# A change to a kernel

A Trainium2 kernel in Tile. Each change is traced through the code before it is run; then its result is given, and at the end why.

## The inputs

From the reference program:

~~~python
D_MODEL = 1024
BATCH = 1
SEQ = 256
DEPTH = 2
MEM_LEN = 256
MLA_HEADS = 8
MLA_NOPE = 64
MLA_ROPE = 32
MLA_V = 64
MLA_Q_RANK = 384
MLA_KV_RANK = 256
ROPE_BASE = 10000.0
NSA_HEADS = 8
NSA_KV_HEADS = 2
NSA_GROUP = NSA_HEADS // NSA_KV_HEADS
NSA_DH = 64
CMP_STRIDE = 16
CMP_BLOCK = 2 * CMP_STRIDE
CMP_HIDDEN = 128
SEL_BLOCK = 64
N_SEL = 16
WINDOW = 512
FORCED_SCORE = 1e4
XA_HEADS = 4
XA_DH = D_MODEL // XA_HEADS
D_FF = 2816
CONV_W = 3
QB = 128
DEEPNORM_ALPHA = (2.0 * DEPTH) ** 0.25
DEEPNORM_BETA = (8.0 * DEPTH) ** -0.25
LN_EPS = 1e-5
RMS_EPS = 1e-6
NEG = -1e30
IN_SPLITS = (
    MLA_Q_RANK,
    MLA_KV_RANK,
    MLA_ROPE,
    NSA_HEADS * NSA_DH,
    NSA_KV_HEADS * NSA_DH,
    NSA_KV_HEADS * NSA_DH,
    NSA_KV_HEADS * NSA_DH,
    NSA_KV_HEADS * NSA_DH,
    NSA_KV_HEADS * NSA_DH,
    NSA_KV_HEADS * NSA_DH,
    NSA_HEADS * 3,
)
IN_COLS = sum(IN_SPLITS)
MIX_WIDTH = MLA_HEADS * MLA_V + NSA_HEADS * NSA_DH
~~~

The reference program's inputs, by name, type and shape:

~~~text
x: float32 [1, 256, 1024]
mem: float32 [1, 256, 1024]
ln_in_g: float32 [1024]
ln_in_b: float32 [1024]
ln_mem_g: float32 [1024]
ln_mem_b: float32 [1024]
w_in: float32 [2, 1024, 1976]
mla_cq_g: float32 [2, 384]
mla_w_uq: float32 [2, 384, 768]
mla_ckv_g: float32 [2, 256]
mla_w_ukv: float32 [2, 256, 1024]
nsa_pe_k: float32 [2, 32, 64]
nsa_w1_k: float32 [2, 2048, 128]
nsa_b1_k: float32 [2, 128]
nsa_w2_k: float32 [2, 128, 64]
nsa_pe_v: float32 [2, 32, 64]
nsa_w1_v: float32 [2, 2048, 128]
nsa_b1_v: float32 [2, 128]
nsa_w2_v: float32 [2, 128, 64]
w_out: float32 [2, 1024, 1024]
ln1_g: float32 [2, 1024]
ln1_b: float32 [2, 1024]
xa_wq: float32 [2, 1024, 1024]
xa_wkv: float32 [2, 1024, 2048]
xa_wo: float32 [2, 1024, 1024]
ln2_g: float32 [2, 1024]
ln2_b: float32 [2, 1024]
ffn_w_up: float32 [2, 1024, 5632]
ffn_conv_w: float32 [2, 3, 5632]
ffn_conv_b: float32 [2, 5632]
ffn_w_down: float32 [2, 2816, 1024]
ln3_g: float32 [2, 1024]
ln3_b: float32 [2, 1024]
~~~

## The kernel

This version passes the check below. Parts that the changes do not touch are left out, as marked.

~~~python
import math
from contextlib import ExitStack
import numpy as np
import concourse.bass as bass
import concourse.tile as tile
from concourse import mybir
from concourse._compat import with_exitstack
F32 = mybir.dt.float32
F32R = mybir.dt.float32r
BF16 = mybir.dt.bfloat16
AF = mybir.ActivationFunctionType
ALU = mybir.AluOpType
AX = mybir.AxisListType
PSUM = bass.MemoryType.PSUM
P = 128
D = 1024
S = 256
DEPTH = 2
NT = S // P
KD = D // P
QR = 384
KVR = 256
NOPE = 64
ROPE = 32
HM = 8
HN = 8
DH = 64
XH = 4
DFF = 2816
NF = DFF // P
NC = 15
ALPHA = (2.0 * DEPTH) ** 0.25
LN_EPS = 1e-5
RMS_EPS = 1e-6
BIG = 1e30
C_CQ, C_CKV, C_NQ, C_KC, C_KS, C_VS, C_KW, C_VW = 0, 384, 672, 1184, 1440, 1568, 1696, 1824
PAR = {}
# ... lines 38 to 44 left out
NPAR = _n
def consts():
    f = np.float32
    ident = np.eye(P, dtype=f)
    q = np.arange(P)[:, None]
    k = np.arange(S)[None, :]
    dist = (P + q - k).astype(f)
    neg = np.where(dist >= 0, -dist, -BIG).astype(f)
    tri = np.where(dist >= 0, 0.0, -BIG).astype(f)
    inv = (np.float32(10000.0) ** (-np.arange(0, ROPE, 2, dtype=f) / np.float32(ROPE))).astype(f)
    ang = np.arange(S, dtype=f)[:, None] * inv[None, :]
    cos, sin = np.cos(ang).astype(f), np.sin(ang).astype(f)
    cs = np.ones((P, S), f)
    cs[64:80], cs[80:96] = cos.T, cos.T
    cs[96:112], cs[112:128] = -sin.T, sin.T
    kcs = np.concatenate([cos, cos, -sin, sin], 1).reshape(NT, P, 64).transpose(1, 0, 2)
    slopes = (2.0 ** (-8.0 * np.arange(1, HN + 1) / HN)).astype(f)
    t = np.arange(S).reshape(NT, P).T[:, :, None, None]
    cend = (np.arange(16) * 16 + 31)[None, None, None, :]
    ok = (cend <= t) & (np.arange(16) < NC)
    ok = np.broadcast_to(ok, (P, NT, HN, 16))
    ctab = np.where(ok, -(slopes * 8.0)[None, None, :, None] * (t - cend), -BIG).astype(f)
    return {
        "c_ident": ident, "c_neg": neg, "c_tri": tri, "c_cs": cs, "c_kcs": np.ascontiguousarray(kcs),
        "c_ctab": np.ascontiguousarray(ctab), "c_cok": np.ascontiguousarray(ok.astype(f)),
    }
CFG = [
    {'attn': 'kc nq1 nq0 par k cmp v mem tab qk0 cq qk1 cps ckv cmt fill av0 qk2 av1 av2 ch qk3 kr mq2 mq0 fill mkv par2 mq1 mq3 av3 mqk2 mqk3 mqk0 mqk1 mav0 mav1 fill mav3 mav2', 'cross': 'q2 q3 q0 q1 qk2 qk3 qk0 v0 v2 v1 qk1 av2 av0 v3 av1 av3', 'ev': [[[0, 0], [1, 0]], [1, 1]], 'fill': 2, 'lnfill': 3, 'vord': (1, 0, 3, 2), 'xt': ('q1', 'k1', 'q0'), 'opt': {'B': 0, 'M': 1, 'C': 0, 'N00': 0, 'N01': 0, 'N10': 0, 'N11': 0, 'N20': 0, 'N21': 0, 'R0': 1, 'R1': 1, 'K': 0, 'H': 0, 'X0': 0, 'X1': 1}, 'lnact': {'in': [0, 1], 'mem': [1, 0], '1': [1, 1], '2': [0, 0], '3': [0, 1]}, 'last': 5, 'natural': 0, 'bank': {'acc0': 'a', 'acc1': 'a', 'fill': 'a', 'proj': 'a', 'pv': 'a', 'mpv': 'b', 'mlav': 'b', 'xpv': 'b', 'nat': 'a', 'lnt': 'b', 'par': 'a', 'projt': 'a', 'cmp': 'b', 'cmps': 'b', 'cmpt': 'a', 'pt': 'b', 'qk': 'b', 'cht': 'a', 'mla': 'a', 'mqk': 'b', 'xq': 'a', 'xqk': 'a', 'xpt': 'b', 'up': 'b'}},
    {'attn': 'kc nq1 nq0 k cmp v qk0 cps ckv cmt av0 qk1 qk2 cq av1 ch av2 qk3 kr mq0 mkv mq3 mq1 av3 mqk0 mq2 mqk1 mqk3 mav0 mav3 mqk2 mav1 mav2', 'cross': 'q0 q1 q2 q3 qk0 v0 v2 av0 v1 qk1 qk2 qk3 v3 av2 av3 av1', 'ev': [[[0, 0], [0, 0]], [1, 1]], 'fill': 2, 'lnfill': 2, 'vord': (0, 1, 2, 3), 'xt': ('q1', 'k1', 'q0'), 'opt': {'B': 0, 'M': 1, 'C': 0, 'N00': 0, 'N01': 0, 'N10': 0, 'N11': 0, 'N20': 0, 'N21': 0, 'R0': 0, 'R1': 0, 'K': 0, 'H': 0, 'X0': 1, 'X1': 1}, 'lnact': {'in': [1, 1], 'mem': [1, 1], '1': [1, 1], '2': [0, 0], '3': [0, 0]}, 'last': 5, 'natural': 1, 'bank': {'acc0': 'a', 'acc1': 'a', 'fill': 'a', 'proj': 'a', 'pv': 'a', 'mpv': 'b', 'mlav': 'b', 'xpv': 'a', 'nat': 'a', 'lnt': 'b', 'par': 'b', 'projt': 'a', 'cmp': 'b', 'cmps': 'b', 'cmpt': 'a', 'pt': 'b', 'qk': 'b', 'cht': 'a', 'mla': 'a', 'mqk': 'a', 'xq': 'b', 'xqk': 'b', 'xpt': 'b', 'up': 'b'}},
]
SIZES = (4, 6, 6)
BUFS = {"a": 4, "b": 4}
@with_exitstack
def trunk(ctx: ExitStack, tc: tile.TileContext, a: dict, out: bass.AP):
    nc = tc.nc
    V, A, G, T = nc.vector, nc.scalar, nc.gpsimd, nc.tensor
    const = ctx.enter_context(tc.tile_pool(name="const", bufs=1))
    wp = ctx.enter_context(tc.tile_pool(name="wp", bufs=1))
    big = ctx.enter_context(tc.tile_pool(name="big", bufs=1))
    tmp = ctx.enter_context(tc.tile_pool(name="tmp", bufs=2))
    st = ctx.enter_context(tc.tile_pool(name="st", bufs=4))
    ps_ = ctx.enter_context(tc.tile_pool(name="ps", bufs=2, space=PSUM))
    cfg = dict(CFG[0])
    def bank(kind):
        tag = cfg['bank'][kind]
        return ps_.tile([P, 512], F32, name=kind, tag=tag, bufs=BUFS[tag])
    def loadc(name, shape, dtype=F32):
        t = const.tile(shape, dtype, name=name, tag=name)
        nc.sync.dma_start(t, a[name])
        return t
    def bcast(vec, n):
        return bass.AP(tensor=vec.tensor, offset=vec.offset, ap=[[0, P], [1, n]])
    RAW, HL, PP = SIZES
    def piece(nk, n, segs, wn=None, cols=None):
        r = wp.tile([P, 1024], F32, name="raw", tag="raw", bufs=RAW)
        rv = r[:, :nk * n].rearrange("p (k n) -> p k n", k=nk)
        for krange, crange, src, *pr in segs:
            p0, p1 = pr[0] if pr else (0, P)
            nc.sync.dma_start(rv[p0:p1, krange[0]:krange[1], crange[0]:crange[1]], src)
        wn = wn or n
        h = wp.tile([P, 1024], F32R, name="hi", tag="hi", bufs=HL)
        lo = wp.tile([P, 1024], F32R, name="lo", tag="lo", bufs=HL)
        hv = h[:, :nk * wn].rearrange("p (k n) -> p k n", k=nk)
        lv = lo[:, :nk * wn].rearrange("p (k n) -> p k n", k=nk)
        for rs, ds in cols or [(lambda v: v, lambda v: v)]:
            x_, h_, l_ = rs(rv), ds(hv), ds(lv)
            A.activation(h_, x_, AF.Copy)
            V.tensor_tensor(l_, x_, h_.bitcast(F32), op=ALU.subtract)
        return hv, lv
    def wmat(w, cuts, ks=KD, cols=None, wn=None):
        n = sum(c1 - c0 for c0, c1 in cuts)
        per = max(1, 1024 // (wn or n))
        out_ = []
        for k0 in range(0, ks, per):
# ... lines 119 to 125 left out
            out_ += [(h[:, i], lo[:, i]) for i in range(k1 - k0)]
        return out_
    def scale_by(o, x, c, act):
        if act:
            A.activation(o, x, AF.Copy, scale=c)
        else:
            V.tensor_scalar(o, x, c, None, op0=ALU.mult)
    def copy_(o, x, act):
        if act:
            A.activation(o, x, AF.Copy)
        else:
            V.tensor_copy(o, x)
    def split(hl, x):
        A.activation(hl[0], x, AF.Copy)
        V.tensor_tensor(hl[1], x, hl[0].bitcast(F32), op=ALU.subtract)
    def mm_nat(o, xh_, xl_, t, ws):
        for k, (h, lo) in enumerate(ws):
            T.matmul(o, xh_[:, t, k], h, start=k == 0, stop=False)
            T.matmul(o, xh_[:, t, k], lo, start=False, stop=False)
            T.matmul(o, xl_[:, t, k], h, start=False, stop=k == len(ws) - 1)
    def mm_tr(o, xh_, xl_, ws, m0):
        ms = slice(m0, m0 + P)
        for k, (h, lo) in enumerate(ws):
            T.matmul(o, h[:, ms], xh_[:, :, k], start=k == 0, stop=False)
            T.matmul(o, h[:, ms], xl_[:, :, k], start=False, stop=False)
            T.matmul(o, lo[:, ms], xh_[:, :, k], start=False, stop=k == len(ws) - 1)
    xn = [big.tile([P, D], F32, name=f"x{t}", tag=f"x{t}") for t in range(NT)]
    nc.sync.dma_start(xn[0], a["x"][0, 0:P, :])
    def load_gb(g, b, tags=("vmla", "k0")):
        ts_ = []
        for v, tag in zip((g, b), tags):
            t = big.tile([P, D], F32, name="gb" + tag, tag=tag)
            nc.sync.dma_start(t, bcast(v, D))
            ts_.append(t)
        return ts_
    nc.sync.dma_start(xn[1], a["x"][0, P:2 * P, :])
    rows = big.tile([1, 2, D], F32, name="rows", tag="oTh")
    for i, v in enumerate(("ln_in_g", "ln_in_b")):
        nc.scalar.dma_start(rows[:, i], a[v].rearrange("(o d) -> o d", o=1))
    ident = loadc("c_ident", [P, P])
    ones = big.tile([P, 512], F32R, name="ones", tag="q0")
    V.memset(ones.bitcast(F32), 1.0)
    def warm(n, cols):
        pw = bank("lnt")
        for i in range(n):
            T.matmul(pw[:, 0:cols], ones[:, 0:P], ones[:, 0:cols], start=i == 0, stop=i == n - 1)
    mhalf = const.tile([P, 1], F32, name="mhalf", tag="mhalf")
    V.memset(mhalf, -0.5)
    def rsqrt(o, x):
        G.tensor_tensor(o, x, mhalf, op=ALU.pow)
    def layer_norm(y, gb, accs=None, act=False):
        mv = st.tile([P, 6], F32, name="mv", tag="mv")
        s6 = None if act else st.tile([P, 2, 6], F32, name="s6", tag="s6")
# ... lines 179 to 185 left out
        if act:
            jk = tmp.tile([P, D], BF16, name="jkn", tag="hs", bufs=1)
            if accs is None:
                A.activation(jk, y, AF.Copy, accum_out=mv[:, 0:1])
                V.tensor_scalar(mv[:, 4:5], mv[:, 0:1], -1.0 / D, None, op0=ALU.mult)
            else:
                V.tensor_scalar(mv[:, 4:5], mv[:, 0:1], mv[:, 1:2], -1.0 / D, op0=ALU.add, op1=ALU.mult)
            A.activation(jk, y, AF.Square, bias=mv[:, 4:5], accum_out=mv[:, 5:6])
            V.tensor_scalar(mv[:, 2:3], mv[:, 5:6], 1.0 / D, LN_EPS, op0=ALU.mult, op1=ALU.add)
            mu, sub = mv[:, 4:5], ALU.add
        else:
            V.bn_aggr(mv[:, 0:2], s6)
            V.tensor_scalar(mv[:, 2:3], mv[:, 1:2], LN_EPS, None, op0=ALU.add)
            mu, sub = mv[:, 0:1], ALU.subtract
        rsqrt(mv[:, 3:4], mv[:, 2:3])
        for c in range(2):
            sl = slice(c * 512, (c + 1) * 512)
            g_, b_ = [v[c] if isinstance(v, list) else v[:, sl] for v in gb]
            V.scalar_tensor_tensor(y[:, sl], y[:, sl], mu, g_, op0=sub, op1=ALU.mult)
            V.scalar_tensor_tensor(y[:, sl], y[:, sl], mv[:, 3:4], b_, op0=ALU.mult, op1=ALU.add)
    def transposed(x, t, xh, xl):
        for c in range(2):
            pt = bank("lnt")
            for i in range(4):
                k = 4 * c + i
                T.transpose(pt[:, i * P:(i + 1) * P], x[:, k * P:(k + 1) * P], ident)
            pv = pt.rearrange("p (k n) -> p k n", k=4)
            h = xh[:, t, 4 * c:4 * c + 4]
            A.activation(h, pv, AF.Copy)
            V.tensor_tensor(xl[:, t, 4 * c:4 * c + 4], pv, h.bitcast(F32), op=ALU.subtract)
    def new_xT():
        return [big.tile([P, NT, KD, P], F32R, name="xT" + s, tag="xT" + s) for s in "hl"]
    warm(8, 256)
    gb = []
    for i in range(2):
        gb.append([bank("fill") for _ in range(2)])
        for c in range(2):
            T.matmul(gb[i][c], ones[0:1, 0:P].bitcast(F32), rows[:, i, c * 512:(c + 1) * 512], start=True, stop=True)
    xh, xl = new_xT()
    for t in range(NT):
# ... lines 226 to 230 left out
    par = const.tile([P, NPAR], F32, name="par", tag="par")
    def load_params(tiles):
        src = {
            "cw": a["ffn_conv_w"].rearrange("l c (f p) -> (l c f) p", p=P),
            "cb": a["ffn_conv_b"].rearrange("l (f p) -> (l f) p", p=P),
            "b1k": a["nsa_b1_k"],
            "b1v": a["nsa_b1_v"],
            "cqg": a["mla_cq_g"].rearrange("l (f p) -> (l f) p", p=P),
            "ckvg": a["mla_ckv_g"].rearrange("l (f p) -> (l f) p", p=P),
            "pek": a["nsa_pe_k"].rearrange("l (i q) d -> (l i) (q d)", q=2),
            "pev": a["nsa_pe_v"].rearrange("l (i q) d -> (l i) (q d)", q=2),
        }
        for tl in tiles:
            prow = tmp.tile([P, P], F32, name="prow", tag="pT", bufs=4)
            m = 0
            for name, (r0, n) in PAR.items():
                i0, i1 = max(r0, tl * P), min(r0 + n * DEPTH, tl * P + P)
                if i0 < i1:
                    nc.sync.dma_start(prow[i0 - tl * P:i1 - tl * P, :], src[name][i0 - r0:i1 - r0, :])
                    m = i1 - tl * P
            pt = bank("par")
            T.transpose(pt[:, :m], prow[:m, :], ident[:m, :m])
            V.tensor_copy(par[:, tl * P:tl * P + m], pt[:, :m])
    def pcol(name, l, i, n=1):
        r0, r = PAR[name]
        c = r0 + l * r + i
        return par[:, c:c + n]
    tri = const.tile([P, S], F32, name="c_tri", tag="c_tri")
    cs = const.tile([P, S], F32, name="c_cs", tag="c_cs")
    kcs = const.tile([P, NT, 64], F32, name="c_kcs", tag="c_kcs")
    ctab = const.tile([P, NT, HN, 16], F32, name="c_ctab", tag="c_ctab")
    cok = const.tile([P, NT, HN, 16], F32, name="c_cok", tag="c_cok")
    alibi = const.tile([P, HN, S], BF16, name="alibi", tag="alibi")
    def load_tables():
        neg = tmp.tile([P, S], F32, name="neg", tag="pT", bufs=4)
        nc.sync.dma_start(neg, a["c_neg"])
        for h in range(HN):
            G.tensor_scalar(alibi[:, h, :], neg, float(8.0 * 2.0 ** (-(h + 1))), None, op0=ALU.mult)
        nc.sync.dma_start(tri, a["c_tri"])
        nc.sync.dma_start(cs, a["c_cs"])
        nc.sync.dma_start(kcs, a["c_kcs"])
        nc.sync.dma_start(ctab, a["c_ctab"])
        nc.sync.dma_start(cok, a["c_cok"])
    mh, ml = [big.tile([P, NT, KD, P], F32R, name="mT" + s, tag="mT" + s) for s in "hl"]
    def mem_norm():
        mb = big.tile([P, NT, D], F32, name="mb", tag="xkl")
        mg = big.tile([P, 2, D], F32, name="mg", tag="xkh")
        mn, mgb = [mb[:, t] for t in range(NT)], [mg[:, i] for i in range(2)]
        for i, v in enumerate(("ln_mem_g", "ln_mem_b")):
            nc.sync.dma_start(mgb[i], bcast(a[v], D))
        for t in range(NT):
            nc.sync.dma_start(mn[t], a["mem"][0, t * P:(t + 1) * P, :])
        for t in range(NT):
            layer_norm(mn[t], mgb, act=cfg['lnact']['mem'][t])
            transposed(mn[t], t, mh, ml)
    class KV:
        pass
    def kv_work(l):
        kv = KV()
        kv.k = [big.tile([P, KD, S], F32R, name="xk" + s, tag="xk" + s) for s in "hl"]
        kv.v = big.tile([P, NT, D], F32, name="xv", tag="xv")
        w = a["xa_wkv"][l]
        def kpart(i):
            ws = wmat(w, [(i * 256, (i + 1) * 256)])
            pa = bank("fill")
            for m in range(2):
                mm_tr(pa[:, m * S:(m + 1) * S], mh, ml, ws, m * P)
            split([k[:, 2 * i:2 * i + 2, :] for k in kv.k], pa.rearrange("p (m n) -> p m n", m=2))
        def vpart(i, hl=None):
            ws = wmat(w, [(D + i * 256, D + (i + 1) * 256)])
            pa = bank("fill")
            for t in range(NT):
                mm_nat(pa[:, t * S:(t + 1) * S], mh, ml, t, ws)
            src = pa.rearrange("p (t n) -> p t n", t=NT)
            if hl is None:
                A.activation(kv.v[:, :, i * 256:(i + 1) * 256], src, AF.Copy)
            else:
                split(hl, src)
        kv.work = [lambda i=i: kpart(i) for i in range(4)]
        kv.vwork = {i: lambda *hl, i=i: vpart(i, *hl) for i in CFG[l]['vord']}
        return kv
    kvs = {}
    def fill(kv, n):
        for _ in range(n):
            if kv.work:
                kv.work.pop(0)()
            elif kv.vwork:
                kv.vwork.pop(next(iter(kv.vwork)))()
    def residual_ln(accs, t, gb, kind):
        layer_norm(xn[t], gb, [accs[t, c] for c in range(2)], act=cfg['lnact'][kind][t])
    def proj(wsf, xTh, xTl):
        accs = {}
        for c in range(2):
            ws = wsf(c)
            for t in range(NT):
                pa = accs[t, c] = bank(f"acc{t}")
                mm_nat(pa, xTh, xTl, t, ws)
        return accs
    for l in range(DEPTH):
        cfg.update(CFG[l])
        w = a["w_in"][l]
        qs = [big.tile([P, 4, S], F32R, name=f"qs{g}", tag=f"q{g}") for g in range(2)]
        kk = [big.tile([P, 2, 2, S], F32R, name=f"kk{g}", tag=f"k{g}") for g in range(2)]
        kc = st.tile([P, 2, 2, 16], F32R, name="kc", tag="kc", bufs=1)
        vsl = big.tile([P, NT, P], F32, name="vsl", tag="vsl")
        vwn = big.tile([P, NT, P], F32, name="vwn", tag="vwn")
        gates = st.tile([P, NT, 24], F32, name="gates", tag="gates", bufs=1)
        kr = st.tile([P, NT, P], F32, name="kr", tag="kr", bufs=1)
        cqn = big.tile([P, NT, 640], F32, name="cqn", tag="vmla")
        def rms(pa, t, n, o):
            jk = tmp.tile([P, 384], F32, name="jk", tag="pT", bufs=4)
            ss = st.tile([P, 4], F32, name="ss", tag="ss")
            A.activation(jk[:, :n], pa[:, :n], AF.Square, accum_out=ss[:, 0:1])
            V.tensor_scalar(ss[:, 1:2], ss[:, 0:1], 1.0 / n, RMS_EPS, op0=ALU.mult, op1=ALU.add)
            rsqrt(ss[:, 2:3], ss[:, 1:2])
            scale_by(cqn[:, t, o:o + n], pa[:, :n], ss[:, 2:3], cfg['opt'][f'R{o > 0:d}'])
        def in_cq():
            ws = wmat(w, [(0, 384)])
            for t in range(NT):
                pa = bank("proj")
                mm_nat(pa[:, :384], xh, xl, t, ws)
                rms(pa, t, QR, 0)
        def in_ckv():
            ws = wmat(w, [(384, 672)])
            for t in range(NT):
# ... lines 356 to 359 left out
                m1 = st.tile([P, 64], F32, name="m1", tag="m1", bufs=2)
# ... lines 361 to 366 left out
        def in_v():
            ws = wmat(w, [(1568, 1696), (1824, 1976)])
            for t in range(NT):
                pa = bank("proj")
                mm_nat(pa[:, :280], xh, xl, t, ws)
                A.activation(vsl[:, t, :], pa[:, 0:128], AF.Copy)
                A.activation(vwn[:, t, :], pa[:, 128:256], AF.Copy)
                A.activation(gates[:, t, :], pa[:, 256:280], AF.Exp, scale=-1.0)
            V.tensor_scalar(gates, gates, 1.0, None, op0=ALU.add)
            V.reciprocal(gates, gates)
        def in_nq(i):
# ... lines 378 to 386 left out
            for g in range(2):
                a0, b0 = (0, 64) if g == 0 else (64, 0)
                hi = qs[g][a0:a0 + 64, 2 * i:2 * i + 2, :]
                A.activation(hi, pv[a0:a0 + 64], AF.Copy)
                V.tensor_tensor(qs[g][b0:b0 + 64, 2 * i:2 * i + 2, :], pv[a0:a0 + 64], hi.bitcast(F32),
                                op=ALU.subtract)
        def in_k():
# ... lines 394 to 398 left out
            for g in range(2):
                a0 = 64 * g
                src = pv[a0:a0 + 64]
                hi = kk[g][a0:a0 + 64, 0]
                A.activation(hi, src, AF.Copy)
                A.activation(kk[g][64 - a0:128 - a0, 0], src, AF.Copy)
                V.tensor_tensor(kk[g][a0:a0 + 64, 1], src, hi.bitcast(F32), op=ALU.subtract)
                G.memset(kk[g][64 - a0:128 - a0, 1].bitcast(F32), 0.0)
        def in_kc():
# ... lines 408 to 415 left out
            for j, nm in ((0, "pek"), (1, "pev")):
                ch, cl = [tmp.tile([P, 272], F32R, name="c2" + s_, tag="pp", bufs=PP) for s_ in "hl"]
                pv = pbs[j].rearrange("p (i q) -> p q i", q=2)
                for g in range(2):
                    for q in range(2):
                        o_ = ch[64 * q:64 * q + 64, g * P:(g + 1) * P]
                        src = pv[64 * g:64 * g + 64, q, :]
                        A.activation(o_, src, AF.Copy)
                        V.tensor_tensor(cl[64 * q:64 * q + 64, g * P:(g + 1) * P], src, o_.bitcast(F32),
                                        op=ALU.subtract)
                c2.append((ch, cl))
            return c2
        def compress(c2):
            hid = bank("cmp")
            for j, s_ in enumerate("kv"):
# ... lines 431 to 435 left out
                for i0 in range(0, 8, 4):
                    h, lo = piece(4, 256, [((0, 4), (s * P, (s + 1) * P), w1[s, :, i0:i0 + 4]) for s in range(2)])
                    for i in range(i0, i0 + 4):
                        o = hid[0:34, j * 256:(j + 1) * 256]
                        c_h, c_l = ch[:, i:i + 265:8], cl[:, i:i + 265:8]
                        T.matmul(o, c_h, h[:, i - i0], start=i == 0, stop=False)
                        T.matmul(o, c_h, lo[:, i - i0], start=False, stop=False)
                        T.matmul(o, c_l, h[:, i - i0], start=False, stop=i == 7)
            hs = tmp.tile([34, 512], F32, name="hs", tag="hs", bufs=1)
            copy_(hs, hid[0:34, :], cfg['opt']['H'])
            pt = bank("cmp")
            for i in range(4):
                T.transpose(pt[:, i * 34:(i + 1) * 34], hs[:, i * P:(i + 1) * P], ident[0:34, 0:34])
            ht = st.tile([P, 2, 2, 34], F32, name="ht", tag="ht", bufs=1)
            A.activation(ht.rearrange("p a b c -> p (a b c)"), pt[:, 0:136], AF.Copy)
            u = st.tile([P, 2, 2, 15], F32, name="u", tag="cu", bufs=1)
            for j, s_ in enumerate("kv"):
                bs = st.tile([P, 1], F32, name="bs", tag="bs")
                V.scalar_tensor_tensor(bs, ht[:, j, 0, 32:33], pcol("b1" + s_, l, 0), ht[:, j, 1, 33:34],
                                       op0=ALU.add, op1=ALU.add)
                V.scalar_tensor_tensor(u[:, j], ht[:, j, 0, 0:32].rearrange("p (g c) -> p g c", g=2)[:, :, 0:15], bs,
                                       ht[:, j, 1, 0:32].rearrange("p (g c) -> p g c", g=2)[:, :, 1:16],
                                       op0=ALU.add, op1=ALU.add)
            uf = u.rearrange("p j g b -> p (j g b)")
            u2 = st.tile([P, 2, 2, 15], F32, name="u2", tag="cu2", bufs=1)
            u2f = u2.rearrange("p j g b -> p (j g b)")
            V.tensor_tensor(u2f, uf, uf, op=ALU.mult)
            V.tensor_scalar(u2f, u2f, 0.044715, 1.0, op0=ALU.mult, op1=ALU.add)
            V.tensor_tensor(u2f, u2f, uf, op=ALU.mult)
            A.activation(u2f, u2f, AF.Tanh, scale=math.sqrt(2.0 / math.pi))
            gk = st.tile([P, 2, 15], F32, name="gek", tag="gek", bufs=1)
            V.scalar_tensor_tensor(gk, u2[:, 0], 1.0, u[:, 0], op0=ALU.add, op1=ALU.mult)
            gv = st.tile([P, 2, 4, 32], F32, name="gev", tag="gev", bufs=1)
            G.memset(gv, 0.0)
            for g in range(2):
                four = lambda v: v[:, 1, g, None, :].to_broadcast([P, 4, NC])
                V.scalar_tensor_tensor(gv[:, g, :, 0:NC], four(u2), 1.0, four(u), op0=ALU.add, op1=ALU.mult)
            w2 = tmp.tile([P, 3, 64], F32, name="w2", tag="w2", bufs=1)
            for i, s_ in enumerate("kkv"):
                nc.sync.dma_start(w2[:, i, :], a["nsa_w2_" + s_][l])
            pc = bank("cmp")
            T.matmul(pc[:, 0:30], w2[:, 0:2, :], gk, start=True, stop=True)
            for g in range(2):
                T.matmul(pc[:, 128 + g * 64:192 + g * 64], gv[:, g].rearrange("p i b -> p (i b)"), w2[:, 2, :],
                         start=True, stop=True)
            pv = pc[:, :30].rearrange("p (g b) -> p g b", g=2)
            V.memset(kc.bitcast(F32), 0.0)
            V.tensor_scalar(kc[:, :, 0, 0:NC], pv, 0.5, None, op0=ALU.mult)
            V.scalar_tensor_tensor(kc[:, :, 1, 0:NC], pv, 0.5, kc[:, :, 0, 0:NC].bitcast(F32),
                                   op0=ALU.mult, op1=ALU.subtract)
            vct = st.tile([P, 2, 64], F32, name="vct", tag="vct", bufs=1)
            V.tensor_scalar(vct, pc[:, 128:256].rearrange("p (g d) -> p g d", g=2), 0.5, None, op0=ALU.mult)
            return vct
        def put_o(po, kt, n=1):
            hi = oh[:, :, kt:kt + n]
            src = po[:, 0:n * S].rearrange("p (j t n) -> p t j n", j=n, t=NT)
            A.activation(hi, src, AF.Copy)
            V.tensor_tensor(ol[:, :, kt:kt + n], src, hi.bitcast(F32), op=ALU.subtract)
        def probs(heads, scale, shape, mult):
            sm = st.tile(shape, F32, name="sm", tag="sm", bufs=8)
            out_ = []
            for parts, tables, sc, kind in heads:
                p = tmp.tile([P, 384], F32, name="p", tag="pp", bufs=PP)
                nm = st.tile([P, 2], F32, name="nm", tag="nm", bufs=8)
                pc = [p[:, 0:128], p[:, 128:384]]
                scs = [sc(sm, i) for i in range(2)]
                for i, ps in enumerate(parts):
                    V.tensor_tensor_reduce(out=pc[i], in0=ps, in1=tables[i], op0=ALU.add, op1=ALU.min,
                                           scale=-scale, scalar=3e38, accum_out=nm[:, i:i + 1])
                for i in range(2):
                    A.activation(pc[i], pc[i], AF.Exp, bias=nm[:, i:i + 1], scale=-1.0, accum_out=scs[i])
                out_.append((p, pc, scs, kind))
            V.reciprocal(sm, sm)
            if mult is not None:
                V.tensor_tensor(sm, sm, mult, op=ALU.mult)
            for p, pc, scs, kind in out_:
                for i in range(2):
                    scale_by(pc[i], pc[i], scs[i], cfg['opt'][f"N{kind}{i}"])
            return [o[0] for o in out_]
        def p_transposed(p, eng):
            pt = bank("pt")
            for c in range(3):
                T.transpose(pt[:, c * P:(c + 1) * P], p[:, c * P:(c + 1) * P], ident)
            t = tmp.tile([P, 384], F32, name="pT", tag="pT", bufs=4)
            if eng == 0:
                A.activation(t, pt[:, :384], AF.Copy)
            else:
                V.tensor_copy(t, pt[:, :384])
            return t
        def pv_mm(o, pt, v0, v1, first, last):
            T.matmul(o, v0, pt[:, 0:256], start=first, stop=False)
            T.matmul(o[:, P:S], v1, pt[:, 256:384], start=False, stop=last)
        ps = {}
        def nsa_qk(j):
# ... lines 530 to 534 left out
            heads = []
            gt = gates.rearrange("p t (g j c) -> p t g j c", g=2, j=4)[:, :, :, j, 1:3]
            n = (4, 2, 1)[cfg['opt']["B"]]
            def flush():
                g0, b0_ = heads[0][0:2]
                gs, bs = (slice(0, 2) if n == 4 else slice(g0, g0 + 1)), (slice(b0_, b0_ + 1) if n == 1 else slice(0, 2))
                ng, nb = gs.stop - gs.start, bs.stop - bs.start
                o = probs([(parts, tb_, lambda sm, t, g=g - gs.start, br=br - bs.start: sm[:, t, g, br:br + 1], br)
                           for g, br, parts, tb_ in heads], 0.125, [P, 2, ng, nb], gt[:, :, gs, bs])
                for (g, br, *_), p in zip(heads, o):
                    ps[j + 4 * g, br] = p
                heads.clear()
# ... lines 547 to 551 left out
                tb = [alibi[:, h, P:S], alibi[:, h, :]]
                for br in range(2):
                    heads.append((g, br, [b0[:, g * S + br * P:g * S + (br + 1) * P], b1[:, br * S:(br + 1) * S]], tb))
                    if len(heads) == n:
                        flush()
        def cmp_probs():
            pb = bank("cmps")
            for t in range(NT):
                for h in range(HN):
                    g, j = divmod(h, 4)
                    c0 = (t * HN + h) * 32
                    T.matmul(pb[:, c0:c0 + 32], qs[g][:, j, t * P:(t + 1) * P], kc[:, g], start=True, stop=True)
            sc = st.tile([P, 256], F32, name="sc", tag="sc", bufs=1)
            f = sc.rearrange("p (a b) -> p a b", b=16)
            pv = pb.rearrange("p (a c b) -> p a c b", c=2, b=16)
            V.tensor_tensor(f, pv[:, :, 1], ctab.rearrange("p t h b -> p (t h) b"), op=ALU.add)
            V.tensor_tensor(f, pv[:, :, 0], f, op=ALU.add)
            mx = st.tile([P, 16], F32, name="cmx", tag="cmx", bufs=1)
            V.tensor_reduce(mx, f, axis=AX.X, op=ALU.max)
            bc = lambda x: x[:, :, None].to_broadcast([P, 16, 16])
            G.tensor_tensor(f, f, bc(mx), op=ALU.subtract)
            A.activation(f, f, AF.Exp, scale=0.125)
            G.tensor_tensor(sc, sc, cok.rearrange("p t h b -> p (t h b)"), op=ALU.mult)
            V.tensor_reduce(mx, f, axis=AX.X, op=ALU.add)
            V.tensor_scalar(mx, mx, 1e-30, None, op0=ALU.max)
            V.reciprocal(mx, mx)
            g0 = gates.rearrange("p t (h c) -> p t h c", c=3)[:, :, :, 0]
            V.tensor_tensor(mx.rearrange("p (t h) -> p t h", t=NT), mx.rearrange("p (t h) -> p t h", t=NT), g0,
                            op=ALU.mult)
            pc = st.tile([P, NT, HN, 32], F32, name="pc", tag="pc", bufs=1)
            G.memset(pc, 0.0)
            V.tensor_tensor(pc.rearrange("p t h b -> p (t h) b")[:, :, 0:16], f, bc(mx), op=ALU.mult)
            return pc
        def cmp_transposed(pc):
            pt = bank("cmpt")
            for g in range(2):
                for t in range(NT):
                    T.transpose(pt[:, g * S + t * P:g * S + (t + 1) * P],
                                pc[:, t, 4 * g:4 * g + 4, :].rearrange("p h b -> p (h b)"), ident)
            pct = st.tile([P, 2, S], F32, name="pct", tag="pct", bufs=1)
            A.activation(pct, pt.rearrange("p (g n) -> p g n", g=2), AF.Copy)
            return pct
        def nsa_av(j, pct, vct):
            pts = {(g, br): p_transposed(ps.pop((j + 4 * g, br)), cfg['ev'][0][br][g]) for br in range(2) for g in range(2)}
            po = bank("pv")
            for br, v in ((0, vsl), (1, vwn)):
                for g in range(2):
                    vs = slice(64 * g, 64 * g + 64)
                    pv_mm(po[vs, 0:S], pts[g, br], v[:, 0, vs], v[:, 1, vs], br == 0, False)
            for g in range(2):
                js = slice(32 * j, 32 * j + 32)
                T.matmul(po[64 * g:64 * g + 64, 0:S], vct[js, g, :], pct[js, g, :], start=False, stop=True)
            put_o(po, j)
        def ch_transposed():
            ch = new_xT()
            for k in range(5):
                pb = bank("cht")
                for t in range(NT):
                    T.transpose(pb[:, t * P:(t + 1) * P], cqn[:, t, k * P:(k + 1) * P], ident)
                gcol = pcol("cqg", l, k) if k < 3 else pcol("ckvg", l, k - 3)
                pv = pb[:, 0:S].rearrange("p (t n) -> p t n", t=NT)
                A.activation(ch[0][:, :, k], pv, AF.Copy, scale=gcol)
                V.scalar_tensor_tensor(ch[1][:, :, k], pv, gcol, ch[0][:, :, k].bitcast(F32),
                                       op0=ALU.mult, op1=ALU.subtract)
            return ch
        def mla_kv(ch):
            ckh, ckl = ch[0][:, :, 3:5], ch[1][:, :, 3:5]
# ... lines 619 to 622 left out
            vmla = big.tile([P, NT, 512], F32, name="vmla", tag="vmla")
            for i in range(2):
# ... lines 625 to 627 left out
                pv = pb.rearrange("p (m n) -> p m n", m=2)
                A.activation(kT[i][0:64, 0:4:2, :], pv[0:64], AF.Copy)
                copy_(kT[i][0:64, 1:4:2, :], pv[64:128], cfg['opt']['K'])
            for t in range(NT):
                pa = bank("mlav")
                mm_nat(pa, ckh, ckl, t, [(h[:, 512:1024], lo[:, 512:1024]) for h, lo in ws])
                A.activation(vmla[:, t, :], pa, AF.Copy)
            return vmla
        def mla_rope_k():
            pb = bank("mla")
            for t in range(NT):
                T.transpose(pb[:, t * P:(t + 1) * P], kr[:, t, :], ident)
            if cfg['opt']['C']:
                V.tensor_copy(kT[0][64:128, 0], pb[64:128, 0:S])
                src = kT[0][64:128, 0:1]
                G.tensor_copy(kT[0][64:128, 1:4], src.to_broadcast([64, 3, S]))
                G.tensor_copy(kT[1][64:128], src.to_broadcast([64, 4, S]))
            else:
                for g in range(2):
                    V.tensor_copy(kT[g][64:128], pb[64:128, None, 0:S].to_broadcast([64, 4, S]))
        def mla_q(ch, hp):
            r2 = lambda v: v.rearrange("p k (h c) -> p (k h) c", h=2)
            cols = [(lambda v: r2(v), lambda v: r2(v)[:, :, 0:96]),
                    (lambda v: r2(v)[:, :, 80:96], lambda v: r2(v)[:, :, 96:112]),
                    (lambda v: r2(v)[:, :, 64:80], lambda v: r2(v)[:, :, 112:128])]
            ws = wmat(a["mla_w_uq"][l], [(hp * 192, (hp + 1) * 192)], ks=3, cols=cols, wn=256)
            pb = bank("mla")
            for i in range(2):
                mm_tr(pb[:, i * S:(i + 1) * S], ch[0], ch[1], ws, i * P)
            j = 2 * (hp % 2)
            V.tensor_tensor(qT[hp // 2][:, j:j + 2, :], pb.rearrange("p (i n) -> p i n", i=2),
                            cs[:, None, :].to_broadcast([P, 2, S]), op=ALU.mult)
        def mla_qk(hp):
            heads = []
            for i in range(2):
                g, j = divmod(2 * hp + i, 4)
                b0 = bank("mqk")
                T.matmul(b0[:, 0:P], qT[g][:, j, 0:P], kT[g][:, j, 0:P], start=True, stop=True)
                T.matmul(b0[:, P:P + S], qT[g][:, j, P:S], kT[g][:, j, :], start=True, stop=True)
                heads.append(([b0[:, 0:128], b0[:, 128:384]], [tri[:, P:S], tri],
                              lambda sm, t, i=i: sm[:, i, t:t + 1], 2))
            if cfg['opt']["M"]:
                o = [probs([h[:2] + (lambda sm, t: sm[:, t:t + 1], 2)], (NOPE + ROPE) ** -0.5, [P, 2], None)[0]
                     for h in heads]
            else:
                o = probs(heads, (NOPE + ROPE) ** -0.5, [P, 2, 2], None)
            for i in range(2):
                ps["m", 2 * hp + i] = o[i]
        def mla_av(hp, vmla):
            pts = [p_transposed(ps.pop(("m", 2 * hp + i)), cfg['ev'][1][i]) for i in range(2)]
            po = bank("mpv")
            for i in range(2):
                vs = slice((2 * hp + i) * 64, (2 * hp + i + 1) * 64)
                pv_mm(po[64 * i:64 * i + 64, 0:S], pts[i], vmla[:, 0, vs], vmla[:, 1, vs], True, True)
            put_o(po, 4 + hp)
        e = {}
        def mla_v():
            e["vmla"] = mla_kv(e["ch"])
        def new_o():
            return [big.tile([P, NT, KD, P], F32R, name="oT" + s, tag="oT" + s) for s in "hl"]
        def mem():
            mem_norm()
            kvs[0] = kv_work(0)
        steps = {
            "kc": lambda: e.update(c2=in_kc()),
            "k": in_k,
            "v": in_v,
            "cq": in_cq,
            "ckv": in_ckv,
            "par": lambda: load_params((0,)),
            "par2": lambda: load_params((1, 2, 3)),
            "tab": load_tables,
            "cmp": lambda: e.update(vct=compress(e["c2"])),
            "mem": mem,
            "cps": lambda: e.update(pc=cmp_probs()),
            "cmt": lambda: e.update(pct=cmp_transposed(e["pc"])),
            "ch": lambda: e.update(ch=ch_transposed()),
            "mkv": mla_v,
            "kr": mla_rope_k,
            "fill": lambda: fill(kvs[l], 1),
        }
        for i in range(4):
            if i < 2:
                steps[f"nq{i}"] = lambda i=i: in_nq(i)
            steps[f"qk{i}"] = lambda i=i: nsa_qk(i)
            steps[f"av{i}"] = lambda i=i: nsa_av(i, e["pct"], e["vct"])
            steps[f"mq{i}"] = lambda i=i: mla_q(e["ch"], i)
            steps[f"mqk{i}"] = lambda i=i: mla_qk(i)
            steps[f"mav{i}"] = lambda i=i: mla_av(i, e["vmla"])
        for name in cfg['attn'].split():
            if name in ("av0", "mav0") and not e.get("o"):
                e["o"] = True
                oh, ol = new_o()
            if name in ("kr", "mq0", "mkv") and "qT" not in e:
                qT = e["qT"] = [big.tile([P, 4, S], F32, name=f"qT{g}", tag=f"q{g}") for g in range(2)]
                kT = [big.tile([P, 4, S], F32, name=f"kT{g}", tag=f"k{g}") for g in range(2)]
# ... lines 724 to 726 left out
        def wout(c):
            c0, c1 = c * 512, (c + 1) * 512
            ws = []
            for i in range(2):
                segs = []
                for g in range(2):
                    r0 = 512 + 256 * g + 128 * i
                    segs.append(((0, 2), (0, 512), wo[r0:r0 + 128, c0:c1].rearrange("(k p) n -> p k n", p=64),
                                 (64 * g, 64 * g + 64)))
                h, lo = piece(2, 512, segs)
                ws += [(h[:, k], lo[:, k]) for k in range(2)]
            return ws + wmat(wo, [(c0, c1)], ks=4)
        accs = proj(wout, oh, ol)
        xh, xl = new_xT()
# ... lines 741 to 746 left out
        oh, ol = [big.tile([P, NT, KD, P], F32R, name="xo" + s, tag="oT" + s) for s in "hl"]
        xscale = 256 ** -0.5
        xp = {}
        def xa_q(i):
            ws = wmat(a["xa_wq"][l], [(i * 256, (i + 1) * 256)])
            pb = bank("xq")
            for m in range(2):
                mm_tr(pb[:, m * S:(m + 1) * S], xh, xl, ws, m * P)
            q = big.tile([P, 2, 2, S], F32R, name="qx", tag=("q0", "q1", "k1")[len(qx) % 3])
            qx[i] = [q[:, 0], q[:, 1]]
            src = pb.rearrange("p (m n) -> p m n", m=2)
            A.activation(qx[i][0], src, AF.Copy, scale=-xscale)
            V.scalar_tensor_tensor(qx[i][1], src, -xscale, qx[i][0].bitcast(F32), op0=ALU.mult, op1=ALU.subtract)
        def xa_qk(hd):
            pb = bank("xqk")
            for t in range(NT):
                o, ts_ = pb[:, t * S:(t + 1) * S], slice(t * P, (t + 1) * P)
                for k in range(2):
                    (qh, ql), (kh, kl) = [q[:, k, ts_] for q in qx[hd]], [x[:, 2 * hd + k] for x in kvs[l].k]
                    T.matmul(o, qh, kh, start=k == 0, stop=False)
                    T.matmul(o, qh, kl, start=False, stop=False)
                    T.matmul(o, ql, kh, start=False, stop=k == 1)
            pv = pb.rearrange("p (t n) -> p t n", t=NT)
            mx = st.tile([P, 2], F32, name="xm", tag="nm", bufs=8)
            V.tensor_reduce(mx, pv, axis=AX.X, op=ALU.min)
            sm = st.tile([P, 2], F32, name="xs", tag="sm", bufs=8)
            p = xp[hd] = [tmp.tile([P, S], F32, name=f"xp{t}", tag="pp", bufs=PP) for t in range(NT)]
# ... lines 774 to 778 left out
        def xa_v(i):
            if not vx:
                vx.extend(big.tile([P, NT, D], F32R, name="xv" + s, tag="xT" + s) for s in "hl")
            v, *hl = [x[:, :, i * 256:(i + 1) * 256] for x in (kvs[l].v, *vx)]
            if i in kvs[l].vwork:
                kvs[l].vwork.pop(i)(hl)
            else:
                split(hl, v)
        def xa_av(hd):
# ... lines 788 to 792 left out
            pT = big.tile([P, 2, 2, S], F32R, name="pTx", tag=cfg['xt'][len(pTx) % len(cfg['xt'])])
# ... lines 794 to 826 left out
        fr = [big.tile([P, KD, S], F32R, name="fr" + s, tag="oT" + s) for s in "hl"]
        def up_piece(j):
# ... lines 829 to 831 left out
            if j < cfg['natural']:
                nt = big.tile([P, NT, 512], F32, name="nat", tag="k1")
# ... lines 834 to 839 left out
            for i in range(2):
# ... lines 841 to 850 left out
                for s in range(2):
                    ft = s * NF + f
                    u = pb[:, s * S:(s + 1) * S]
                    c = tmp.tile([P, S], F32, name="cv", tag=("pp", "pT")[s], bufs=(PP, 4)[s])
# ... lines 855 to 865 left out
        def down_mm(f, w_, t, c):
            h, lo = w_
            fh, fl = down[f]
            ts_ = slice(t * P, (t + 1) * P)
            cs_ = slice(c * 512, (c + 1) * 512)
            o = accs[t, c]
            T.matmul(o, fh[:, ts_], h[:, cs_], start=f == 0, stop=False)
            T.matmul(o, fh[:, ts_], lo[:, cs_], start=False, stop=False)
            T.matmul(o, fl[:, ts_], h[:, cs_], start=False, stop=f == NF - 1)
        def down_w(f):
            return wmat(wdn[f * P:(f + 1) * P], [(0, 1024)], ks=1)[0]
        def down_piece(f):
            w_ = down_w(f)
            for t in range(NT):
                for c in range(2):
                    down_mm(f, w_, t, c)
# ... lines 882 to 909 left out
_INS = ['x', 'mem', 'ln_in_g', 'ln_in_b', 'ln_mem_g', 'ln_mem_b', 'w_in', 'mla_cq_g', 'mla_w_uq', 'mla_ckv_g',
# ... lines 911 to 913 left out
def kernel(**inputs):
# ... lines 915 to 920 left out
    for name, v in given.items():
        arrays[f"in_{name}"] = v
        args[name] = nc.dram_tensor(f"in_{name}", v.shape, mybir.dt.from_np(v.dtype), kind="ExternalInput").ap()
    o = nc.dram_tensor("out_0", (1, S, D), F32, kind="ExternalOutput").ap()
# ... lines 925 to 929 left out
~~~

## The check

Each version is built for the chip and then run in the instruction-level simulator with its race detector on. The run must end, and the outputs must be finite and agree with the reference within bounds. A version can fail by a data race, a semaphore race, a deadlock, NaN or inf, wrong values, a read of memory that it has not written, or a refusal by the build. The simulator fills memory that was never written with NaN and refuses most reads of bytes that still belong to an earlier tile. Tile gives a tile its slot at its first write; tiles of one tag take their slots in the order in which the code first writes them, while other ready work may be reordered; a deadlock over slots is found when the kernel is built.

## Change 1, to the kernel above

~~~diff
--- before.py
+++ after.py
@@ -63,10 +63,13 @@
     cend = (np.arange(16) * 16 + 31)[None, None, None, :]
     ok = (cend <= t) & (np.arange(16) < NC)
     ok = np.broadcast_to(ok, (P, NT, HN, 16))
-    ctab = np.where(ok, -(slopes * 8.0)[None, None, :, None] * (t - cend), -BIG).astype(f)
+    order = np.arange(HN).reshape(2, 4).T.reshape(-1)
+    ctab = np.where(ok, -(slopes[order] * 8.0)[None, None, :, None] * (t - cend), -BIG).astype(f)
+    half = np.repeat(0.5 * np.eye(HN, dtype=f), 16, 0)
     return {
         "c_ident": ident, "c_neg": neg, "c_tri": tri, "c_cs": cs, "c_kcs": np.ascontiguousarray(kcs),
         "c_ctab": np.ascontiguousarray(ctab), "c_cok": np.ascontiguousarray(ok.astype(f)),
+        "c_half": half,
     }
 CFG = [
     {'attn': 'kc nq1 nq0 par k cmp v mem tab qk0 cq qk1 cps ckv cmt fill av0 qk2 av1 av2 ch qk3 kr mq2 mq0 fill mkv par2 mq1 mq3 av3 mqk2 mqk3 mqk0 mqk1 mav0 mav1 fill mav3 mav2', 'cross': 'q2 q3 q0 q1 qk2 qk3 qk0 v0 v2 v1 qk1 av2 av0 v3 av1 av3', 'ev': [[[0, 0], [1, 0]], [1, 1]], 'fill': 2, 'lnfill': 3, 'vord': (1, 0, 3, 2), 'xt': ('q1', 'k1', 'q0'), 'opt': {'B': 0, 'M': 1, 'C': 0, 'N00': 0, 'N01': 0, 'N10': 0, 'N11': 0, 'N20': 0, 'N21': 0, 'R0': 1, 'R1': 1, 'K': 0, 'H': 0, 'X0': 0, 'X1': 1}, 'lnact': {'in': [0, 1], 'mem': [1, 0], '1': [1, 1], '2': [0, 0], '3': [0, 1]}, 'last': 5, 'natural': 0, 'bank': {'acc0': 'a', 'acc1': 'a', 'fill': 'a', 'proj': 'a', 'pv': 'a', 'mpv': 'b', 'mlav': 'b', 'xpv': 'b', 'nat': 'a', 'lnt': 'b', 'par': 'a', 'projt': 'a', 'cmp': 'b', 'cmps': 'b', 'cmpt': 'a', 'pt': 'b', 'qk': 'b', 'cht': 'a', 'mla': 'a', 'mqk': 'b', 'xq': 'a', 'xqk': 'a', 'xpt': 'b', 'up': 'b'}},
@@ -260,6 +263,7 @@
     kcs = const.tile([P, NT, 64], F32, name="c_kcs", tag="c_kcs")
     ctab = const.tile([P, NT, HN, 16], F32, name="c_ctab", tag="c_ctab")
     cok = const.tile([P, NT, HN, 16], F32, name="c_cok", tag="c_cok")
+    half = const.tile([P, HN], F32, name="c_half", tag="c_half")
     alibi = const.tile([P, HN, S], BF16, name="alibi", tag="alibi")
     def load_tables():
         neg = tmp.tile([P, S], F32, name="neg", tag="pT", bufs=4)
@@ -271,6 +275,7 @@
         nc.sync.dma_start(kcs, a["c_kcs"])
         nc.sync.dma_start(ctab, a["c_ctab"])
         nc.sync.dma_start(cok, a["c_cok"])
+        nc.sync.dma_start(half, a["c_half"])
     mh, ml = [big.tile([P, NT, KD, P], F32R, name="mT" + s, tag="mT" + s) for s in "hl"]
     def mem_norm():
         mb = big.tile([P, NT, D], F32, name="mb", tag="xkl")
@@ -465,26 +470,25 @@
             A.activation(u2f, u2f, AF.Tanh, scale=math.sqrt(2.0 / math.pi))
             gk = st.tile([P, 2, 15], F32, name="gek", tag="gek", bufs=1)
             V.scalar_tensor_tensor(gk, u2[:, 0], 1.0, u[:, 0], op0=ALU.add, op1=ALU.mult)
-            gv = st.tile([P, 2, 4, 32], F32, name="gev", tag="gev", bufs=1)
+            gv = st.tile([P, 4, 2, 16], F32, name="gev", tag="gev", bufs=1)
             G.memset(gv, 0.0)
             for g in range(2):
                 four = lambda v: v[:, 1, g, None, :].to_broadcast([P, 4, NC])
-                V.scalar_tensor_tensor(gv[:, g, :, 0:NC], four(u2), 1.0, four(u), op0=ALU.add, op1=ALU.mult)
+                V.scalar_tensor_tensor(gv[:, :, g, 0:NC], four(u2), 1.0, four(u), op0=ALU.add, op1=ALU.mult)
             w2 = tmp.tile([P, 3, 64], F32, name="w2", tag="w2", bufs=1)
             for i, s_ in enumerate("kkv"):
                 nc.sync.dma_start(w2[:, i, :], a["nsa_w2_" + s_][l])
             pc = bank("cmp")
             T.matmul(pc[:, 0:30], w2[:, 0:2, :], gk, start=True, stop=True)
-            for g in range(2):
-                T.matmul(pc[:, 128 + g * 64:192 + g * 64], gv[:, g].rearrange("p i b -> p (i b)"), w2[:, 2, :],
-                         start=True, stop=True)
+            T.matmul(pc[:, 128:192], gv.rearrange("p j g b -> p (j g b)"), w2[:, 2, :], start=True, stop=True)
             pv = pc[:, :30].rearrange("p (g b) -> p g b", g=2)
             V.memset(kc.bitcast(F32), 0.0)
             V.tensor_scalar(kc[:, :, 0, 0:NC], pv, 0.5, None, op0=ALU.mult)
             V.scalar_tensor_tensor(kc[:, :, 1, 0:NC], pv, 0.5, kc[:, :, 0, 0:NC].bitcast(F32),
                                    op0=ALU.mult, op1=ALU.subtract)
-            vct = st.tile([P, 2, 64], F32, name="vct", tag="vct", bufs=1)
-            V.tensor_scalar(vct, pc[:, 128:256].rearrange("p (g d) -> p g d", g=2), 0.5, None, op0=ALU.mult)
+            vct = st.tile([P, HN, 64], F32, name="vct", tag="vct", bufs=1)
+            V.tensor_tensor(vct, pc[:, None, 128:192].to_broadcast([P, HN, 64]),
+                            half[:, :, None].to_broadcast([P, HN, 64]), op=ALU.mult)
             return vct
         def put_o(po, kt, n=1):
             hi = oh[:, :, kt:kt + n]
@@ -558,7 +562,7 @@
             pb = bank("cmps")
             for t in range(NT):
                 for h in range(HN):
-                    g, j = divmod(h, 4)
+                    j, g = divmod(h, 2)
                     c0 = (t * HN + h) * 32
                     T.matmul(pb[:, c0:c0 + 32], qs[g][:, j, t * P:(t + 1) * P], kc[:, g], start=True, stop=True)
             sc = st.tile([P, 256], F32, name="sc", tag="sc", bufs=1)
@@ -575,21 +579,17 @@
             V.tensor_reduce(mx, f, axis=AX.X, op=ALU.add)
             V.tensor_scalar(mx, mx, 1e-30, None, op0=ALU.max)
             V.reciprocal(mx, mx)
-            g0 = gates.rearrange("p t (h c) -> p t h c", c=3)[:, :, :, 0]
-            V.tensor_tensor(mx.rearrange("p (t h) -> p t h", t=NT), mx.rearrange("p (t h) -> p t h", t=NT), g0,
-                            op=ALU.mult)
-            pc = st.tile([P, NT, HN, 32], F32, name="pc", tag="pc", bufs=1)
-            G.memset(pc, 0.0)
-            V.tensor_tensor(pc.rearrange("p t h b -> p (t h) b")[:, :, 0:16], f, bc(mx), op=ALU.mult)
-            return pc
+            g0 = gates.rearrange("p t (g j c) -> p t j g c", g=2, c=3)[:, :, :, :, 0]
+            m4 = mx.rearrange("p (t j g) -> p t j g", t=NT, g=2)
+            V.tensor_tensor(m4, m4, g0, op=ALU.mult)
+            V.tensor_tensor(f, f, bc(mx), op=ALU.mult)
+            return sc
         def cmp_transposed(pc):
             pt = bank("cmpt")
-            for g in range(2):
-                for t in range(NT):
-                    T.transpose(pt[:, g * S + t * P:g * S + (t + 1) * P],
-                                pc[:, t, 4 * g:4 * g + 4, :].rearrange("p h b -> p (h b)"), ident)
-            pct = st.tile([P, 2, S], F32, name="pct", tag="pct", bufs=1)
-            A.activation(pct, pt.rearrange("p (g n) -> p g n", g=2), AF.Copy)
+            for t in range(NT):
+                T.transpose(pt[:, t * P:(t + 1) * P], pc[:, t * P:(t + 1) * P], ident)
+            pct = st.tile([P, S], F32, name="pct", tag="pct", bufs=1)
+            A.activation(pct, pt[:, 0:S], AF.Copy)
             return pct
         def nsa_av(j, pct, vct):
             pts = {(g, br): p_transposed(ps.pop((j + 4 * g, br)), cfg['ev'][0][br][g]) for br in range(2) for g in range(2)}
@@ -599,8 +599,7 @@
                     vs = slice(64 * g, 64 * g + 64)
                     pv_mm(po[vs, 0:S], pts[g, br], v[:, 0, vs], v[:, 1, vs], br == 0, False)
             for g in range(2):
-                js = slice(32 * j, 32 * j + 32)
-                T.matmul(po[64 * g:64 * g + 64, 0:S], vct[js, g, :], pct[js, g, :], start=False, stop=True)
+                T.matmul(po[64 * g:64 * g + 64, 0:S], vct[:, 2 * j + g, :], pct, start=False, stop=True)
             put_o(po, j)
         def ch_transposed():
             ch = new_xT()
~~~

### Trace

1. Hunks in order.
- `consts()`: `ctab` slopes are permuted by `order`, and a new array `half` is returned as `"c_half"`.
- Const pool: new tile `half`, [128, 8] F32, tag `c_half`, bufs 1.
- `load_tables()`: one more `nc.sync.dma_start(half, a["c_half"])`.
- `compress()`: `gv` becomes [P,4,2,16]. Two matmuls into `pc[:, 128:256]` become one into `pc[:, 128:192]`. `vct` becomes [P,8,64], written by a `tensor_tensor` of PSUM `pc` and SBUF `half`.
- `cmp_probs()`: slot h maps by `divmod(h, 2)`; the gate view is permuted; the tile `pc` and its memset are gone, and `sc` is returned.
- `cmp_transposed()`: two transposes instead of four; `pct` is [P,256].
- `nsa_av()`: the last matmul pair has K=128 instead of K=32.

2. Slot order. `np.arange(8).reshape(2, 4).T.reshape(-1)` is [0,4,1,5,2,6,3,7]. With `j, g = divmod(h, 2)`, slot 0 is (j0,g0), head 0; slot 1 is (j0,g1), head 4; slot 5 is (j2,g1), head 6; slot 7 is head 7. Head is 4g+j, so `slopes[order]` agrees with the queries `qs[g][:, j, ...]` and keys `kc[:, g]`. `cok` does not depend on the head, so it needs no permutation.

3. Gate view. `gates.rearrange("p t (g j c) -> p t j g c", g=2, c=3)` has j = 24/6 = 4. Index 0 of c leaves [P,2,4,2], with source column 12g+3j, which is 3 times head 4g+j. `m4` splits the 16 columns of `mx` as t, j, g, with column 8t+2j+g, the slot order. The shapes match and the in-place update is elementwise. Closed.

4. Does `sc` hold only finite data in all 256 columns? `f` is a view of all of `sc`, [P,16,16]. The first `tensor_tensor` writes all 16 entries of b from `pb`. The matmul for each slot writes 32 columns from `kc[:, g]`, whose 2x16 columns were zeroed by `V.memset(kc.bitcast(F32), 0.0)` and then partly filled. Slot 15 of t,h starts at 480 and ends at 512, inside the bank. Column b=15 is masked by `ctab` and zeroed by `cok`. A row with nothing allowed has mx = 1e-30 after the max, and 0 times its reciprocal stays 0. Removing the zeroed `pc` leaves no unwritten column.

5. Transposes. t=0 reads `sc[:, 0:128]`, t=1 reads `sc[:, 128:256]`; the outputs go to `pt[:, 0:128]` and `pt[:, 128:256]`. Row 16(2j+g)+b of `pct` is slot 2j+g. The evacuation `A.activation(pct, pt[:, 0:S], AF.Copy)` covers exactly what was written.

6. `gv` and its matmul. `gv[:, :, g, 0:NC]` is [P,4,15], and `four(...)` is [P,4,15]. The flat lhsT column is (2j+g)*16+b, 128 columns, so M=128, and the output is [128,64] with the value vector of (g,b) in row 16(2j+g)+b. `G.memset(gv, 0.0)` covers b=15. The two matmuls in this bank both carry start=True. The Trainium skill's PSUM page says that clears bits over the bank and quadrants, not data. Neither group accumulates further, so columns 0:30 survive.

7. `half` contents. `np.repeat(0.5 * np.eye(HN), 16, 0)` is [128,8], with 0.5 at column p//16. `vct[p, h, :]` is then 0.5 times the value row when p//16 = h, otherwise 0. For j=1, g=1, `vct[:, 3, :]` keeps rows 48 to 63, those of slot 3 in `pct`. The K=128 matmul gives [64,256] at partitions 64g of `po`, the same shape as the output operand before. The arithmetic is the intended one, provided `half` holds its table.

8. Operand legality. `pc[:, None, 128:192].to_broadcast([P, HN, 64])` is the only PSUM input and `half[:, :, None].to_broadcast(...)` is in SBUF, both F32 on VectorE, output in SBUF. The Trainium skill's PSUM page allows at most one PSUM tensor input, which is kept. All operands start at partition 0. Growth in SBUF: `half` 32 bytes and `vct` from 512 to 2048 bytes per partition; `gv` shrinks by 512, the old `pc` of 2048 bytes goes, and `pct` shrinks by 1024. No net growth apart from slot padding.

9. Who writes `half` before its first read? The only writer is `nc.sync.dma_start(half, a["c_half"])` in `load_tables()`, reached through `"tab": load_tables`. The first reader is `V.tensor_tensor(vct, ...)` in `compress()`, reached through `"cmp"`. Layer 0 runs `cfg['attn'].split()` in order:
- 0 kc, 1 nq1, 2 nq0, 3 par, 4 k, 5 cmp, 6 v, 7 mem, 8 tab, 9 qk0, 10 cq, 11 qk1, 12 cps.
So `cmp` is traced at position 5 and `tab` at position 8. The read is traced three steps ahead of the only write.

10. Could something else save it? The name `half` is bound by `const.tile(...)`, which only makes the tile; unlike `loadc`, it starts no DMA. Tile's dependencies come from traced accesses in code order, so the later DMA is at best a write after the read and cannot become its producer. The other tables are safe in this order: `ctab` and `cok` are first read in `cps`, position 12; `alibi` in `qk0`, position 9; `tri` in the mqk steps. `par`, which `compress` also reads, is loaded at position 3. Only the new table has a reader ahead of `tab`. Lines 724 to 726, which dispatch the steps, are left out; the loop header iterates the string in order. In layer 1 `half` would already be loaded, but layer 0 comes first.

11. Form of the failure. When `vct` reads `half`, the tile has no first write and hence no slot given by one; its bytes were never written. If the access is not stopped at once, the NaN fill would pass into `vct`, then through `T.matmul(po..., vct[:, 2 * j + g, :], pct, ...)` to the output. The read itself is the earlier event. It is no race in the first place.

12. Forecast. The layout, slot order, masks, PSUM flags and shapes hold. The certain fault, on every schedule, is the read of `half` by layer 0's `cmp` before `tab` loads it. It should appear first as a read of never-written memory. NaN in the output is the second possibility, and a build refusal of a tile read before any write is the third.

Verdict before the run: it reads memory that it has not written, or goes out of bounds (chance of passing: 3 in 100).

### Result

The version read memory that it had not written, or went out of bounds.

~~~text
RuntimeError: Attempt to read data for sbuf tensor c_half_180 (id: 30) accessed memory that's uninitialized
~~~

## Trying a fix

Steps 9 and 10 found this fault: the message's `c_half_180` is the tile `half`, tagged `c_half`, read by layer 0's `cmp` ahead of `tab`. The repair must issue its load before `compress`; using `loadc` at the declaration keeps both step orders unchanged.

~~~diff
--- before.py
+++ after.py
@@ -264,5 +264,5 @@
     ctab = const.tile([P, NT, HN, 16], F32, name="c_ctab", tag="c_ctab")
     cok = const.tile([P, NT, HN, 16], F32, name="c_cok", tag="c_cok")
-    half = const.tile([P, HN], F32, name="c_half", tag="c_half")
+    half = loadc("c_half", [P, HN])
     alibi = const.tile([P, HN, S], BF16, name="alibi", tag="alibi")
     def load_tables():
@@ -276,5 +276,4 @@
         nc.sync.dma_start(ctab, a["c_ctab"])
         nc.sync.dma_start(cok, a["c_cok"])
-        nc.sync.dma_start(half, a["c_half"])
     mh, ml = [big.tile([P, NT, KD, P], F32R, name="mT" + s, tag="mT" + s) for s in "hl"]
     def mem_norm():
~~~

The load is now traced before the layer loop, so every read of `half` in `compress` depends on a full write of its 128 by 8 values. The tile, its pool and its 32 bytes per partition stay the same, and the number of DMAs does not change. The remaining risk is an error in the new head layout that the first read hid, but the trace's steps 2 to 6 hold, so a pass is likely. Chance of passing: 93 in 100.

The patched version passed the check.

The run confirms that a load issued at the declaration cures the fault in the simulator; the patched version was not run on a chip. The new slot layout stays whole and both step strings are unchanged. What it gives up is little: the load is no longer grouped with the other tables and is queued on `nc.sync` ahead of the layer work. Moving `tab` ahead of `cmp` in layer 0's string is another place to mend, which no run tested.

## Why change 1 failed

The rule comes from the code's step order together with the message: a tile must be written, in code order, before its first read, and `const.tile(...)` by itself moves no data.

Before the change these lines needed no table: the factor was the immediate 0.5 in `V.tensor_scalar(vct, ...)`. On a chip (not run) the multiply would take whatever SBUF held in place of the 0.5 mask, so `vct` and the output would be harmed unless those bytes happened to hold the table already.

The trace in hindsight. Step 9 decided it, by listing layer 0's attention string and comparing the places of writer and reader. The numbers of steps 2, 4 and 8, recounted, hold: the slot order, the last slot at columns 480 to 512, and the sizes of `vct`, `gv` and `pct`. The dispatch of each name lies in left-out lines, which step 10 said; the result agrees with in-order calls. Step 10's remark that `par` is loaded in time for `compress` also leans on the unprinted `PAR` table. The doubt in steps 11 and 12, a stop at the read, NaN later or a build refusal, is settled: the read was stopped. The patched version passes with the new layout, masks and matmuls unchanged, and in the simulator that bears out the layout reasoning of steps 2 to 8.

To carry over. When a change adds a constant tile whose load sits in one named step and whose reader sits in another, find both steps in the schedule string of the first layer and check that the load comes first.
